# A change to a kernel

A Trainium2 kernel in raw Bass. Each change is traced through the code before it is run; then its result is given, and at the end why.

## The inputs

From the reference program:

~~~python
D_MODEL = 1024
BATCH = 1
SEQ = 256
DEPTH = 2
CHUNK = 64
EPS = 1e-6
N_BRANCHES = 2
D_CONV = D_MODEL
CONV_KERNEL = 31
D_POOL = D_MODEL
POOL_WINDOWS = (2, 4, 8, 16)
N_POOL_GROUPS = len(POOL_WINDOWS)
POOL_GROUP = D_POOL // N_POOL_GROUPS
D_IN = 2 * D_CONV + D_POOL + N_BRANCHES * D_MODEL
N_MOD = 6
PEER_HEADS = 8
PEER_NKEYS = 128
PEER_EXPERTS = PEER_NKEYS * PEER_NKEYS
PEER_DKEY = 256
PEER_DHALF = PEER_DKEY // 2
PEER_TOPK = 16
PEER_BLOCK = 128
kernel_name = "hybrid_gated_conv_pool_peer_encoder"
_drawn_inputs = setup_inputs
def setup_inputs(seed: int = 0) -> dict:
    key = jax.random.key(seed)
    ks = jax.random.split(key, 24)
    f32 = jnp.float32
    L, D = DEPTH, D_MODEL
    nrm = lambda k, shape, s: jax.random.normal(k, shape, f32) * s
    return {
        "x": nrm(ks[0], (BATCH, SEQ, D), 1.0),
        "c": nrm(ks[1], (BATCH, D), 1.0),
        "ada_w": nrm(ks[2], (L, D, N_MOD * D), 0.5 * D ** -0.5),
        "ada_b": nrm(ks[3], (L, N_MOD * D), 0.02),
        "norm1_g": 1.0 + nrm(ks[4], (L, D), 0.05),
        "w_in": nrm(ks[5], (L, D, D_IN), D ** -0.5),
        "b_in": nrm(ks[6], (L, D_IN), 0.02),
        "conv_w": nrm(ks[7], (L, CONV_KERNEL, D_CONV), CONV_KERNEL ** -0.5),
        "conv_b": nrm(ks[8], (L, D_CONV), 0.02),
        "conv_ln_g": 1.0 + nrm(ks[9], (L, D_CONV), 0.05),
        "conv_ln_b": nrm(ks[10], (L, D_CONV), 0.02),
        "w_conv_out": nrm(ks[11], (L, D_CONV, D), D_CONV ** -0.5),
        "pool_w": nrm(ks[12], (L, N_POOL_GROUPS, POOL_GROUP, POOL_GROUP), POOL_GROUP ** -0.5),
        "pool_scale": 0.5 + nrm(ks[13], (L, D_POOL), 0.1),
        "w_out": nrm(ks[14], (L, D, D), D ** -0.5),
        "b_out": nrm(ks[15], (L, D), 0.02),
        "norm2_g": 1.0 + nrm(ks[16], (L, D), 0.05),
        "peer_wq": nrm(ks[17], (L, D, PEER_HEADS * PEER_DKEY), D ** -0.5),
        "peer_keys": nrm(ks[18], (L, PEER_HEADS, 2, PEER_NKEYS, PEER_DHALF), PEER_DHALF ** -0.5),
        "peer_u": nrm(ks[19], (L, PEER_EXPERTS, D), D ** -0.5),
        "peer_v": nrm(ks[20], (L, PEER_EXPERTS, D), 1.0),
        "final_g": 1.0 + nrm(ks[21], (D,), 0.05),
    }
def setup_inputs(seed=0):
    import zlib
    import numpy as np
    out = dict(_drawn_inputs(seed))
    spreads = {}
    factors = {'b_in': 3.423, 'conv_b': 2.781, 'conv_ln_b': 3.377}
    for name, (base, spread) in spreads.items():
        noise = np.random.default_rng([zlib.crc32(name.encode()), seed]).standard_normal(out[name].shape)
        drawn = base * np.exp(spread * noise) if base else spread * noise
        out[name] = __import__('jax').numpy.asarray(drawn.astype(out[name].dtype))
    for name, factor in factors.items():
        out[name] = (out[name] * factor).astype(out[name].dtype)
    return out
~~~

## The kernel

This version passes the check below. Parts that the changes do not touch are left out, as marked.

~~~python
import numpy as np
import concourse.bass as bass
from concourse import mybir
from concourse.alu_op_type import AluOpType as ALU
from contextlib import ExitStack
F32 = mybir.dt.float32
F32R = mybir.dt.float32r
U32 = mybir.dt.uint32
ACT = mybir.ActivationFunctionType
AX = mybir.AxisListType
P = 128
D = 1024
T = 256
DEPTH = 2
KD = D // P
KP = 3
KV = KD - KP
TT = T // P
TAPS = 31
PADC = TAPS - 1
WINDOWS = (2, 4, 8, 16)
PADP = 16
HEADS = 8
HP = 2 * HEADS
NKEYS = 128
TOPK = 16
CHUNKS = NKEYS
EPS = 1e-6
NEG = -3.0e38
SLOTS = 4
SLOT = 2048
SEC = 1024
NB = SEC // SLOTS
CPS = 2
CSEC = SLOTS * CPS
USECS = CHUNKS // CSEC
N_ADA, N_IN = 6, 5
S_ADA01 = 0
S_X = 2
S_IN2 = 5
S_ADA3 = 8
S_ADA4 = 9
S_CO = 10
S_OUT = 11
S_Y = 12
S_Q1 = 14
S_U = 15
S_V = S_U + USECS
N_SEC = S_V + USECS
W_IN, W_CO, W_OUT, W_Q, N_W = 0, 16, 24, 32, 48
def place(n):
    if n < W_CO:
        p = n // 2
        return (S_X, p) if p < 2 else (S_X + 1, p - 2) if p < 6 else (S_X + 2, p - 4)
    if n < W_Q:
        return (S_CO if n < W_OUT else S_OUT), n % 8 // 2
    if n < W_Q + KD:
        return S_Y + (n - W_Q) // 4, n % 4 // 2
    return S_Q1, n % 8 // 2
V_N1, V_BIN, V_CB, V_LG, V_LB, V_PS, V_BO, V_N2 = 0, 8, 48, 56, 64, 72, 80, 88
ROWS_A = 96
V_ADAB, V_C, V_FG = ROWS_A, ROWS_A + 48, ROWS_A + 56
ROWS_B = 64
NVEC = ROWS_A + ROWS_B
M_SH1, M_SC1, M_G1, M_SH2, M_SC2, M_G2 = (KD * i for i in range(6))
TG = 4
NTG = T // TG
TB = 4
def build(nc, x, c, ada_w, ada_b, norm1_g, w_in, b_in, conv_w, conv_b, conv_ln_g, conv_ln_b, w_conv_out,
          pool_w, pool_scale, w_out, b_out, norm2_g, peer_wq, peer_keys, peer_u, peer_v, final_g, out):
    ctx = ExitStack()
    with ctx:
        def sb(name, shape, dt=F32, stack=ctx):
            return stack.enter_context(nc.sbuf_tensor(name, shape, dt))
        def sem(name):
            return ctx.enter_context(nc.semaphore(name))
        ring = sb("ring", [P, SLOTS, SLOT])
        x_t = sb("x_t", [P, KD, T])
        ident = sb("ident", [P, P])
        mean_w = sb("mean_w", [P, P])
# ... lines 81 to 94 left out
        ps = ctx.enter_context(nc.psum_tensor("ps", [P, 8, 512], F32))
        def tile(j):
            return ps[:, j % 4, 0:T]
        def co_tile(j):
            return ps[:, 4 + j % 2, 0:T]
        def pair(j):
            return ps[:, j // 2, (j % 2) * T:(j % 2 + 1) * T]
        def weight_tile(s, j):
            return ring[:, s, :].rearrange("p (k n) -> p k n", k=KD)[:, :, (j % 2) * P:(j % 2 + 1) * P]
        def by_group(v):
            return v.rearrange("p (k n) -> p k n", k=KD)
# ... lines 106 to 111 left out
        u_pad = sb("u_pad", [P, KD, PADC + T], stack=mix)
        conv = sb("conv", [P, KD, T], stack=mix)
        p_pad = sb("p_pad", [P, KD, PADP + T], stack=mix)
        y_parts = ExitStack()
        y_hi = sb("y_hi", [P, KD, T], F32R, stack=y_parts)
        y_lo = sb("y_lo", [P, KD, T], F32R, stack=y_parts)
        y_parts.close()
        win_a = sb("win_a", [P, KD, PADP + T], stack=mix)
        win_b = sb("win_b", [P, KD, PADP + T], stack=mix)
        gate_a, gate_b, q_t = gates_q[:, 0:KD, :], gates_q[:, KD:2 * KD, :], gates_q
        pool_out = sb("pool_out", [P, KD, T], stack=mix)
        val_y = sb("val_y", [P, KD, T], stack=mix)
        keys_n = scaled[:, :, :].rearrange("p k (a n) -> p (k a) n", a=2)
        xn = val_y
        tap_p = scaled[:, 0:2 * KP, :].rearrange("p (b k) t -> p b k t", b=2)
        ada_acc = pool_out[:, :, :].rearrange("p (b k) t -> p b (k t)", b=2)
        ada_acc2 = u_pad[:, :, :].rearrange("p k t -> p (k t)")[:, 0:2 * SEC].rearrange("p (b n) -> p b n", b=2)
        pw = sb("pw", [P, KD, 2 * P], stack=mix)
        cw_n = sb("cw_n", [124, 2, P], stack=mix)
        cw = sb("cw", [P, 2 * 124], stack=mix)
        root = sb("root", [P, T], stack=mix)
        rs = sb("rs", [P, T], stack=mix)
        rows = sb("rows", [P, 2 * DEPTH, P], stack=mix)
        mix.close()
        gs = sb("gs", [P, CHUNKS * T])
        idx_t = sb("idx_t", [P, 3, T])
        part = ExitStack()
        h_hi = sb("h_hi", [P, KD, T], F32R, stack=part)
        h_lo = sb("h_lo", [P, KD, T], F32R, stack=part)
# ... lines 141 to 146 left out
        R0 = 96 * T
        def tail(at, n, dt=F32):
            v = gs[:, R0 + at:R0 + at + n]
            return v if dt is F32 else v.bitcast(dt)
# ... lines 151 to 171 left out
        ring_full = [sem(f"ring_full{s}") for s in range(SLOTS)]
        slot_read = [sem(f"slot_read{s}") for s in range(SLOTS)]
# ... lines 174 to 188 left out
        ada_mm = sem("ada_mm")
# ... lines 190 to 194 left out
        tap_added = sem("tap_added")
# ... lines 196 to 205 left out
        h_ready = sem("h_ready")
        x_sum = sem("x_sum")
        x_lo_ready = sem("x_lo_ready")
        z_out = sem("z_out")
        conv_ready = sem("conv_ready")
        cen_mm = sem("cen_mm")
# ... lines 212 to 245 left out
        def kview(w):
            return w.rearrange("l (k p) n -> l p k n", p=P)
        ada_v, in_v, co_v, wo_v, wq_v = (kview(w) for w in (ada_w, w_in, w_conv_out, w_out, peer_wq))
# ... lines 249 to 251 left out
        pw_v = pool_w.rearrange("l g (k p) d -> l p (g k) d", p=P)
        def slot_done(eng, s, l, section, i=0):
            eng.wait_ge(slot_read[s], (l * N_SEC + i) + (section + 2))
        passed = sem("passed")
        def wait_alone(eng, semaphore, value):
            eng.wait_ge(semaphore, value)
            eng.sem_inc(passed, 1)
        block = ctx.enter_context(nc.Block())
        @block.sync
        def _(sp):
            sp.dma_start(val_y[:, :, :].rearrange("p (a k) t -> p a (k t)", a=TT),
                         x[0].rearrange("(a p) d -> p a d", p=P)).then_inc(x_in, 16)
            def load(l, first, i, s, dst, src):
                sp.wait_ge(slot_read[s], (l * N_SEC + i) + (first + 1))
                sp.dma_start(dst, src).then_inc(ring_full[s], 16)
            def stream(l, first, count, source):
                with sp.Fori(0, count) as i:
                    for s in range(SLOTS):
                        load(l, first, i, s, *source(i, s))
            def columns(l, w):
                return lambda i, s: (ring[:, s, :].rearrange("p (k n) -> p k n", k=KD),
                                     w[l, :, :, bass.ds(i * SEC + s * NB, NB)])
            def experts(l, w):
                return lambda i, s: (ring[:, s, :].rearrange("p (c d) -> p c d", c=CPS),
                                     w[l, :, bass.ds(i * CSEC + s * CPS, CPS), :])
            with sp.Fori(0, DEPTH) as l:
                def mixed(first, count, w, sixth):
                    with sp.Fori(0, count) as i:
                        for s in range(SLOTS):
                            src, at = (w, 0) if s < 2 else (ada_v, sixth * SEC)
                            load(l, first, i, s, ring[:, s, :].rearrange("p (k n) -> p k n", k=KD),
                                 src[l, :, :, bass.ds(i * (2 * NB) + (at + s % 2 * NB), NB)])
                def plain(first, w, section):
                    for s in range(SLOTS):
                        load(l, first, 0, s, *columns(l, w)(section, s))
                stream(l, S_ADA01, 2, columns(l, ada_v))
                for i, slots in enumerate((((in_v, 0), (in_v, 1), (ada_v, 8), (ada_v, 9)),
                                           tuple((in_v, b) for b in range(2, 6)),
                                           ((ada_v, 10), (ada_v, 11), (in_v, 6), (in_v, 7)))):
                    for s, (w, b) in enumerate(slots):
                        load(l, S_X + i, 0, s, ring[:, s, :].rearrange("p (k n) -> p k n", k=KD),
                             w[l, :, :, b * NB:(b + 1) * NB])
                with sp.Fori(0, 3) as i:
                    for s in range(SLOTS):
                        load(l, S_IN2, i, s, *columns(l, in_v)(i + 2, s))
                plain(S_ADA3, ada_v, 3)
                plain(S_ADA4, ada_v, 4)
                plain(S_CO, co_v, 0)
                plain(S_OUT, wo_v, 0)
                mixed(S_Y, 2, wq_v, 5)
                plain(S_Q1, wq_v, 1)
                stream(l, S_U, USECS, experts(l, u_v))
                stream(l, S_V, USECS, experts(l, v_v))
            sp.wait_ge(fin_ready, 2)
            sp.dma_start(out[0].rearrange("(a p) d -> p a d", p=P), o_sb).then_inc(out_done, 16)
            sp.wait_ge(out_done, 16)
        @block.gpsimd
        def _(pool):
            pool.memset(ident[:, :], 0.0)
            pool.memset(mean_w[:, :], 1.0 / D)
            pool.memset(eps[:, :], EPS)
            pool.memset(ones[:, :], 1.0)
# ... lines 314 to 320 left out
            with pool.Fori(0, DEPTH) as l:
# ... lines 322 to 324 left out
                pool.tensor_tensor(xn[:, :, :], x_t[:, :, :], rs[:, :].unsqueeze(1).broadcast_to([P, KD, T]),
                                   ALU.mult).then_inc(xn_ready, 1)
                wait_alone(pool, tap_ready, l * TAPS + 1)
                for tap in range(1, TAPS):
                    pool.wait_ge(tap_ready, l * TAPS + (tap + 1))
                    pool.tensor_tensor(conv[:, KV:KD, :], conv[:, KV:KD, :], tap_p[:, tap % 2, :, :],
                                       ALU.add).then_inc(tap_added, 1)
                    pool.drain()
                wait_alone(pool, z_out, l * (N_IN * KD) + (4 + 3 * KD))
                pool.drain()
                def window(dst, src, g, lo, shift):
                    k = 2 * g
                    end = PADP + T
                    pool.tensor_tensor(dst[:, k:KD, lo:end], src[:, k:KD, lo:end],
                                       src[:, k:KD, lo - shift:end - shift], ALU.add)
                    pool.drain()
# ... lines 341 to 363 left out
                with pool.Fori(0, NTG // TB) as i:
# ... lines 365 to 367 left out
                    for n in range(TB):
# ... lines 369 to 375 left out
                        pool.tensor_scalar(hot1[:, n % 2, TG - 1, :], iota[:, :], own_p[:, 0, t:t + 1],
                                           own_p[:, 1, t:t + 1], ALU.is_equal, ALU.mult).then_inc(hot1_last, 1)
        @block.scalar
        def _(act):
            for l in range(DEPTH):
                at = 0
                for w, n in ((norm1_g, 8), (b_in, 40), (conv_b, 8), (conv_ln_g, 8), (conv_ln_b, 8),
                             (pool_scale, 8), (b_out, 8), (norm2_g, 8)):
                    act.dma_start(rows[at:at + n, 2 * l, :], w[l].rearrange("(r p) -> r p", p=P)).then_inc(rows_in, 16)
                    at += n
                act.dma_start(rows[0:48, 2 * l + 1, :], ada_b[l].rearrange("(r p) -> r p", p=P)).then_inc(rows_in, 16)
# ... lines 387 to 394 left out
            def norm_root(l, n, per):
                act.activation(sq[:, :, :], x_t[:, :, :], ACT.Square).then_inc(sq_ready, 1)
                act.wait_ge(mean_mm, l * per + n)
                act.activation(root[:, :], ps[:, 6, 0:T], ACT.Sqrt, bias=eps[:, 0:1]).then_inc(root_ready, 1)
            def tap_product(l, tap):
                if tap == 0:
                    act.wait_ge(glu_ready, l * KD + KD)
                for k in range(KV, KD if tap < TAPS else KV):
# ... lines 403 to 405 left out
                    else:
                        if k == KV and tap > 2:
                            act.wait_ge(tap_added, l * (TAPS - 1) + (tap - 2))
                        last = act.activation(tap_p[:, tap % 2, k - KV, :], u, ACT.Copy, scale=w)
                    if k == KD - 1:
                        last.then_inc(tap_ready, 1)
            def square(l, j):
                act.wait_ge(x_sum, l * KD + (j + 1))
                act.activation(sq[:, j, :], x_t[:, j, :], ACT.Square).then_inc(sq2_ready, 1)
            def round_w(l, n):
                section, s = place(n)
                if n % 2 == 0:
                    act.wait_ge(ring_full[s], l * (N_SEC * 16) + (section + 1) * 16)
                act.wait_ge(part_mm, l * N_W + (n + 1))
                act.activation(by_group(st_hi[:, n % 2, :]), weight_tile(s, n), ACT.Copy).then_inc(w_hi, 1)
            with act.Fori(0, DEPTH) as l:
# ... lines 422 to 433 left out
                                   scale=amp[:, 0, k:k + 1]).then_inc(h_hi_ready, 1)
                round_w(l, 0)
                act.wait_ge(h_ready, l * KD + KD)
                for i, (dst, func) in enumerate(((val_y, ACT.Identity), (sq, ACT.Sigmoid), (p_pad, ACT.Identity),
                                                 (gate_a, ACT.Sigmoid), (gate_b, ACT.Sigmoid))):
                    for j in range(KD):
                        n = i * KD + j
                        if n < W_CO:
                            if n + 1 < W_CO:
                                round_w(l, n + 1)
                            act.wait_ge(part_mm, l * N_W + (n + 3))
                        elif j % 2 == 0:
                            slot_done(act, j // 2, l, S_IN2 + i - 2)
                        o = dst[:, j, PADP:PADP + T] if i == 2 else dst[:, j, :]
                        act.activation(o, tile(j), func,
                                       bias=lv[:, V_BIN + n:V_BIN + n + 1]).then_inc(z_out, 1)
                        if n >= W_CO:
                            for tap in (2 * (n - W_CO), 2 * (n - W_CO) + 1):
                                tap_product(l, tap)
                for k in range(KD):
                    act.wait_ge(cen_ready, l * KD + (k + 1))
                    act.activation(sq[:, k, :], conv[:, k, :], ACT.Square).then_inc(sqc_ready, 1)
                round_w(l, W_CO)
                act.wait_ge(mean_mm, l * 3 + 2)
                act.activation(root[:, :], ps[:, 6, 0:T], ACT.Sqrt, bias=eps[:, 0:1]).then_inc(root_ready, 1)
                for k in range(KD):
                    act.wait_ge(scaled_ready, l * (2 * KD) + (k + 1))
                    act.activation(conv[:, k, :], scaled[:, k, :], ACT.Silu, bias=lv[:, V_LB + k:V_LB + k + 1],
                                   scale=lv[:, V_LG + k:V_LG + k + 1]).then_inc(conv_act, 1)
                for n in range(W_CO + 1, W_OUT + 1):
# ... lines 464 to 481 left out
                for j in range(HP):
                    if j + 1 < HP:
                        round_w(l, W_Q + j + 1)
                    act.wait_ge(part_mm, l * N_W + (W_Q + j + 3))
                    act.activation(q_t[:, j, :], tile(j), ACT.Copy).then_inc(q_out, 1)
                act.wait_ge(score_mm, l * TT + 2)
                act.activation(scores[:, HP * P:2 * HP * P].rearrange("p (b n) -> p b n", n=512),
                               ps[:, 4:8, :], ACT.Copy).then_inc(score_a, 1)
                def round_u(sec, n):
                    sec, n = sec + n // CSEC, n % CSEC
                    cc, b = sec * CSEC + n, n % 2
                    if b == 0:
                        act.wait_ge(ut_mm, (l * (CHUNKS // 2) + sec * (CSEC // 2)) + (n // 2 + 1))
                    else:
                        slot_done(act, n // CPS, l, S_U, sec)
                    act.wait_ge(s_mm, (l * CHUNKS + cc) + 1)
                    act.activation(st_hi[:, b, :].rearrange("p (a n) -> p a n", a=2),
                                   ps[:, 2 * b:2 * b + 2, :], ACT.Copy).then_inc(ut_hi, 1)
                def gelu(cc, b):
                    act.wait_ge(s_mm, (l * CHUNKS + cc) + 3)
                    act.activation(gs[:, bass.ds(cc * T, T)], ps[:, 4 + b, 0:T], ACT.Gelu).then_inc(s_act, 1)
                def u_section(i, last=False):
                    for n in range(CSEC):
                        if not (last and n == CSEC - 1):
                            round_u(i, n + 1)
                        gelu(i * CSEC + n, n % 2)
# ... lines 508 to 525 left out
                with act.Fori(0, USECS) as i:
                    for n in range(CSEC):
                        b = n % 2
                        if n % CPS == 0:
                            act.wait_ge(ring_full[n // CPS], (l * N_SEC + i) * 16 + (S_V + 1) * 16)
                        act.wait_ge(pv_mm, (l * CHUNKS + i * CSEC) + (n + 1))
                        act.activation(st_hi[:, b, :], ring[:, n // CPS, b * D:(b + 1) * D], ACT.Copy)
# ... lines 533 to 541 left out
        def _(dve):
# ... lines 543 to 551 left out
            def norm_scale(l, n, gain):
                dve.wait_ge(root_ready, n)
                dve.reciprocal(rs[:, :], root[:, :])
                dve.drain()
                for k in range(KD):
                    dve.scalar_tensor_tensor(scaled[:, k, :], x_t[:, k, :], gain(k), rs[:, :], ALU.mult,
                                             ALU.mult).then_inc(scaled_ready, 1)
            wait_alone(dve, c_ready, 1)
            with dve.Fori(0, DEPTH) as l:
                dve.wait_ge(x_ready, l + 1)
                dve.tensor_copy(lv[:, :], vecs[:, bass.ds(l * NVEC, NVEC)])
                dve.memset(u_pad[:, :, 0:PADC], 0.0)
                def ada_steps(section, s, dst, ks=range(KD)):
                    o = dst.rearrange("p (s n) -> p s n", s=2)
                    for k in ks:
                        w = ring[:, s:s + 2, k * NB:(k + 1) * NB]
                        if k == 0:
                            dve.wait_ge(ring_full[s], l * (N_SEC * 16) + (section + 1) * 16)
                            dve.wait_ge(ring_full[s + 1], l * (N_SEC * 16) + (section + 1) * 16)
                            last = dve.tensor_scalar(o, w, c_act[:, 0:1], None, ALU.mult)
                        else:
                            dve.drain()
                            last = dve.scalar_tensor_tensor(o, w, c_act[:, k:k + 1], o, ALU.mult, ALU.add)
                        if k == KD - 1:
                            last.then_inc(slot_read[s], 1)
                            dve.drain().then_inc(slot_read[s + 1], 1)
                            dve.drain().then_inc(ada_part, 1)
                def ada_half(a, q):
                    acc = ada_acc2[:, a - 4, :] if a >= 4 else ada_acc[:, a % 2, :]
                    return acc[:, q * 2 * NB:(q + 1) * 2 * NB]
                def ada_between(n, at, section, s, dst):
                    if at <= n < at + 4:
                        ada_steps(section, s, dst, (2 * (n - at), 2 * (n - at) + 1))
                def rest_w(n):
                    section, s = place(n)
                    dve.wait_ge(w_hi, l * N_W + (n + 1))
                    dve.tensor_tensor(by_group(st_lo[:, n % 2, :]), weight_tile(s, n),
                                      by_group(st_hi[:, n % 2, :]).bitcast(F32),
                                      ALU.subtract).then_inc(slot_read[s] if n % 2 else w_lo, 1)
                def take_mod(a0, a1):
                    dve.wait_ge(ada_mm, l * (2 * N_ADA) + 2 * a1)
                    dve.tensor_tensor(mod[:, a0 * KD:a1 * KD], ps[:, 7, a0 * KD:a1 * KD],
                                      lv[:, V_ADAB + a0 * KD:V_ADAB + a1 * KD], ALU.add)
                    dve.drain()
                ada_steps(S_ADA01, 0, ada_half(0, 0))
# ... lines 597 to 604 left out
                take_mod(0, 2)
                dve.scalar_tensor_tensor(amp[:, 0, :], mod[:, M_SC1:M_SC1 + KD], 1.0, lv[:, V_N1:V_N1 + KD], ALU.add,
                                         ALU.mult).then_inc(mod_ready, 1)
                dve.drain()
                dve.wait_ge(xn_ready, l + 1)
                for k in range(KD):
                    dve.tensor_scalar(h[:, k, :], xn[:, k, :], amp[:, 0, k:k + 1],
                                      mod[:, M_SH1 + k:M_SH1 + k + 1], ALU.mult, ALU.add).then_inc(h_ready, 1)
                dve.drain()
                for k in range(KD):
                    dve.wait_ge(h_hi_ready, l * (2 * KD) + (k + 1))
                    last = dve.tensor_tensor(h_lo[:, k, :], h[:, k, :], h_hi[:, k, :].bitcast(F32), ALU.subtract)
                last.then_inc(x_lo_ready, 1)
                for n in range(W_CO):
                    rest_w(n)
                    ada_between(n, 1, S_X, 2, ada_half(2, 0))
                    ada_between(n, 9, S_X + 2, 0, ada_half(2, 1))
                for j in range(KD):
                    dve.wait_ge(z_out, l * (N_IN * KD) + (4 + KD + j + 1))
                    dve.tensor_tensor(u_pad[:, j, PADC:PADC + T], val_y[:, j, :], sq[:, j, :], ALU.mult).then_inc(glu_ready, 1)
                dve.drain()
                for k in range(KV):
                    dve.tensor_scalar(conv[:, k, :], u_pad[:, k, 0:T], cw[:, k:k + 1],
                                      lv[:, V_CB + k:V_CB + k + 1], ALU.mult, ALU.add)
                with dve.Fori(1, TAPS - 1) as tap:
                    dve.drain()
                    for k in range(KV):
                        dve.scalar_tensor_tensor(conv[:, k, :], u_pad[:, k, bass.ds(tap, T)],
                                                 cw[:, bass.ds(tap * KD + k, 1)], conv[:, k, :], ALU.mult, ALU.add)
                dve.drain()
                for k in range(KV):
                    dve.scalar_tensor_tensor(conv[:, k, :], u_pad[:, k, TAPS - 1:TAPS - 1 + T],
                                             cw[:, (TAPS - 1) * KD + k:(TAPS - 1) * KD + k + 1], conv[:, k, :],
                                             ALU.mult, ALU.add).then_inc(conv_ready, 1)
                for section, a in ((S_ADA3, 3), (S_ADA4, 4)):
                    for q in range(2):
                        ada_steps(section, 2 * q, ada_half(a, q))
                dve.wait_ge(cen_mm, l + 1)
                for k in range(KD):
                    dve.tensor_tensor(conv[:, k, :], conv[:, k, :], ps[:, 5, 0:T], ALU.subtract).then_inc(cen_ready, 1)
                dve.wait_ge(root_ready, l * 3 + 2)
                dve.reciprocal(rs[:, :], root[:, :])
                dve.drain()
                for k in range(KD):
                    dve.tensor_tensor(scaled[:, k, :], conv[:, k, :], rs[:, :], ALU.mult).then_inc(scaled_ready, 1)
                rest_w(W_CO)
                for k in range(KD):
                    dve.wait_ge(conv_act, l * KD + (k + 1))
                    dve.tensor_copy(h_hi[:, k, :], conv[:, k, :]).then_inc(x_hi_ready, 1)
                dve.drain()
                dve.tensor_tensor(h_lo[:, :, :], conv[:, :, :], h_hi[:, :, :].bitcast(F32), ALU.subtract).then_inc(x_lo_ready, 1)
                for j in range(KD):
                    if j % 2 == 0:
                        dve.wait_ge(pool_mm, l * (KD // 2) + (j // 2 + 1))
                    dve.scalar_tensor_tensor(pool_out[:, j, :], pair(j),
                                             lv[:, V_PS + j:V_PS + j + 1], gate_b[:, j, :], ALU.mult,
                                             ALU.mult).then_inc(pool_ready, 1)
                for j in range(KD):
                    if j + 1 < KD:
                        rest_w(W_CO + j + 1)
                    dve.wait_ge(part_mm, l * N_W + (W_CO + j + 3))
                    dve.tensor_tensor(val_y[:, j, :], co_tile(j), gate_a[:, j, :], ALU.mult).then_inc(y_out, 1)
                    dve.drain()
                    dve.tensor_tensor(val_y[:, j, :], val_y[:, j, :], pool_out[:, j, :], ALU.add)
# ... lines 669 to 676 left out
                dve.scalar_tensor_tensor(amp[:, 1, :], mod[:, M_SC2:M_SC2 + KD], 1.0, lv[:, V_N2:V_N2 + KD],
                                         ALU.add, ALU.mult).then_inc(mod_ready, 1)
                for j in range(KD):
                    if j + 1 < KD:
                        rest_w(W_OUT + j + 1)
                    dve.wait_ge(res_ready, l * KD + (j + 1))
                    dve.tensor_tensor(x_t[:, j, :], x_t[:, j, :], scaled[:, j, :], ALU.add).then_inc(x_sum, 1)
                norm_scale(l, l * 3 + 3, lambda k: amp[:, 1, k:k + 1])
                for k in range(KD):
# ... lines 686 to 698 left out
                def rest_u(cc, b):
                    dve.wait_ge(ut_hi, (l * CHUNKS + cc) + 3)
                    dve.tensor_tensor(st_lo[:, b, :].rearrange("p (a n) -> p a n", a=2), ps[:, 2 * b:2 * b + 2, :],
                                      st_hi[:, b, :].bitcast(F32).rearrange("p (a n) -> p a n", a=2),
                                      ALU.subtract).then_inc(ut_lo, 1)
                def top16(values, spare, n_idx):
                    dve.max(best_v[:, 0:8], values)
                    dve.drain()
                    dve.match_replace(out=spare, in_to_replace=best_v[:, 0:8], in_values=values, imm_value=NEG)
                    dve.max_index(n_idx[:, 0:8], best_v[:, 0:8], values)
                    dve.drain()
                    dve.max(best_v[:, 8:16], spare)
                    dve.drain()
                    dve.max_index(n_idx[:, 8:16], best_v[:, 8:16], spare)
                    dve.drain()
# ... lines 714 to 765 left out
                dve.tensor_tensor(picks[:, T:2 * T].rearrange("p (g k) -> p g k", **by_head),
                                  expo.rearrange("p (g k) -> p g k", **by_head),
                                  total_r.unsqueeze(2).broadcast_to([P, TT * HEADS, TOPK]), ALU.mult).then_inc(picks_ready, 1)
                with dve.Fori(0, CSEC // 2) as i:
                    for n in range(2):
# ... lines 771 to 774 left out
                with dve.Fori(12, USECS) as i:
                    for n in range(CSEC):
                        rest_u(i * CSEC + n, n % 2)
                def own_rows(first, n):
                    dve.drain()
                    dve.tensor_copy(own[:, :, 0:n], idx_t[:, 0:2, bass.ds(first, n)])
                    dve.drain()
                def hot_rows(n):
                    for k in range(TG - 1):
                        t = n * TG + k
                        last = dve.tensor_scalar(hot1[:, n % 2, k, :], iota[:, :], own[:, 0, t:t + 1],
                                                 own[:, 1, t:t + 1], ALU.is_equal, ALU.mult)
                    last.then_inc(hot1_ready, 1)
                def weigh(g, b):
                    dve.wait_ge(w_mm, (l * NTG + g) + 3)
                    acts = gs[:, :].rearrange("p (c t) -> p t c", t=T)[:, bass.ds(g * TG, TG), :]
                    dve.tensor_tensor(acts, acts, ps[:, b, :].rearrange("p (t c) -> p t c", t=TG),
                                      ALU.mult).then_inc(w_used, 1)
                own_rows(0, 2 * TG)
                dve.wait_ge(s_act, l * CHUNKS + (CHUNKS + 2))
# ... lines 795 to 807 left out
                with dve.Fori(0, USECS) as i:
                    for n in range(CSEC):
# ... lines 810 to 813 left out
                        if b == CPS - 1:
                            v.then_inc(slot_read[n // CPS], 1)
                        dve.tensor_tensor(p_lo[:, b, :], gs[:, bass.ds(i * (CSEC * T) + n * T, T)],
                                          p_hi[:, b, :].bitcast(F32), ALU.subtract).then_inc(v_lo_ready, 1)
# ... lines 818 to 828 left out
        def _(pe):
# ... lines 830 to 839 left out
                last = pe.transpose(ps[:, 2 * l + 1, 0:ROWS_B], rows[0:ROWS_B, 2 * l + 1, :], ident[0:ROWS_B, 0:ROWS_B])
            last.then_inc(start_mm, 1)
            pe.wait_ge(x_in, 16)
            xin = val_y[:, :, :].rearrange("p (a k) t -> p a (k t)", a=TT)
            def to_channels(src):
                for k in range(KD):
                    for a in range(TT):
                        last = pe.transpose(ps[:, 4 + k // 2, (k % 2) * T + a * P:(k % 2) * T + (a + 1) * P],
                                            src[:, a, k * P:(k + 1) * P], ident[:, :])
                return last
            to_channels(xin).then_inc(start_mm, 1)
            pe.wait_ge(c_ready, 1)
            def mean_of(src, bank, before=lambda k: None):
                for k in range(KD):
                    before(k)
                    last = pe.matmul(ps[:, bank, 0:T], mean_w[:, :], src[:, k, :], start=(k == 0), stop=(k == KD - 1))
                return last
            def section(l, first, i, src, before):
                for j in range(KD):
                    s, half = j // 2, j % 2
                    if half == 0:
                        pe.wait_ge(ring_full[s], (l * N_SEC + i) * 16 + (first + 1) * 16)
                    before(j)
                    for k in range(KD):
                        last = pe.matmul(tile(j), ring[:, s, k * NB + half * P:k * NB + (half + 1) * P],
                                         src[:, k, :], start=(k == 0), stop=(k == KD - 1))
                    if half:
                        last.then_inc(slot_read[s], 1)
            def ada_sum(l, a):
                acc = ada_acc2[:, a - 4, :] if a >= 4 else ada_acc[:, a % 2, :]
                for q in range(2):
                    pe.wait_ge(ada_part, l * (2 * N_ADA) + (2 * a + q + 1))
                    for j in range(q * KD // 2, (q + 1) * KD // 2):
                        last = pe.matmul(ps[:, 7, a * KD + j:a * KD + j + 1], acc[:, j * P:(j + 1) * P], ones[:, 0:1],
                                         start=True, stop=True)
                    last.then_inc(ada_mm, 1)
            def split_tile(l, n, before=None, x_hi=h_hi, x_lo=h_lo, out=None):
                b, (section, s) = n % 2, place(n)
                out = tile(n) if out is None else out
                pe.wait_ge(w_hi, l * N_W + (n + 1))
                if before:
                    before()
                for k in range(KD):
                    pe.matmul(out, st_hi[:, b, k * P:(k + 1) * P], x_hi[:, k, :], start=(k == 0), stop=False)
                if b:
                    slot_done(pe, s, l, section)
                else:
                    pe.wait_ge(w_lo, l * (N_W // 2) + (n // 2 + 1))
                for k in range(KD):
                    pe.matmul(out, st_lo[:, b, k * P:(k + 1) * P], x_hi[:, k, :], start=False, stop=False)
                pe.wait_ge(x_lo_ready, l * 4 + (1 if n < W_CO else 2 if n < W_OUT else 3 if n < W_Q else 4))
                for k in range(KD):
                    last = pe.matmul(out, st_hi[:, b, k * P:(k + 1) * P], x_lo[:, k, :], start=False,
                                     stop=(k == KD - 1))
                last.then_inc(part_mm, 1)
            with pe.Fori(0, DEPTH) as l:
                pe.wait_ge(sq_ready, l + 1)
                mean_of(sq, 6).then_inc(mean_mm, 1)
                pe.wait_ge(small_in, l * (5 * 16) + 5 * 16)
                for j in range(HP):
                    pe.transpose(ps[:, j // 4, (j % 4) * P:(j % 4 + 1) * P], keys_n[:, j, :], ident[:, :])
                for i in range(2):
                    last = pe.transpose(ps[:, 4, i * 124:(i + 1) * 124], cw_n[:, i, :], ident[0:124, 0:124])
                last.then_inc(setup_mm, 1)
                ada_sum(l, 0)
                ada_sum(l, 1)
                pe.wait_ge(setup_ready, l + 1)
                pe.wait_ge(h_hi_ready, l * (2 * KD) + KD)
                for n in range(W_CO):
                    split_tile(l, n, lambda: pe.wait_ge(z_out, l * (N_IN * KD) + (n + 1)))
                ada_sum(l, 2)
                wait_alone(pe, h_ready, l * KD + KD)
                with pe.Fori(0, N_IN - 2) as i:
                    section(l, S_IN2, i, h, lambda j: pe.wait_ge(z_out, (l * (N_IN * KD) + i * KD) + (2 * KD + j + 1)))
                mean_of(conv, 5, lambda k: pe.wait_ge(*((conv_ready, l * KV + (k + 1)) if k < KV else
                                                        (tap_added, (l + 1) * (TAPS - 1))))).then_inc(cen_mm, 1)
                ada_sum(l, 3)
                mean_of(sq, 6, lambda k: pe.wait_ge(sqc_ready, l * KD + (k + 1))).then_inc(mean_mm, 1)
                ada_sum(l, 4)
                pe.wait_ge(pooled_ready, l + 1)
                pe.wait_ge(z_out, l * (N_IN * KD) + (N_IN * KD + 4))
                for j in range(KD):
                    g, half = j // 2, j % 2
                    for k in range(2):
                        last = pe.matmul(pair(j),
                                         pw[:, 2 * g + k, half * P:(half + 1) * P],
                                         (win_a, win_b)[g % 2][:, 2 * g + k, PADP:PADP + T],
                                         start=(k == 0), stop=(k == 1))
                    if half:
                        last.then_inc(pool_mm, 1)
                pe.wait_ge(x_hi_ready, l * (2 * KD) + KD)
                def bank_of(sem_, n, banks):
                    return (lambda: pe.wait_ge(sem_, l * KD + (n % KD - banks + 1))) if n % KD >= banks else None
                for n in range(W_CO, W_OUT):
                    split_tile(l, n, bank_of(y_out, n, 2), out=co_tile(n))
# ... lines 935 to 938 left out
                pe.wait_ge(sum_ready, l + 1)
                pe.matmul(ps[:, 6, 0:T], mean_w[:, :], sq[:, 0, :], start=True, stop=True).then_inc(mean_mm, 1)
                pe.wait_ge(h_hi_ready, l * (2 * KD) + 2 * KD)
                for n in range(HP):
                    split_tile(l, W_Q + n, (lambda: pe.wait_ge(q_out, l * HP + (n - 3))) if n >= 4 else None)
                pe.wait_ge(mod_ready, l * 3 + 2)
                ada_sum(l, 5)
# ... lines 946 to 954 left out
                def turn_u(sec, n):
                    sec, n = sec + n // CSEC, n % CSEC
                    cc, b, s = sec * CSEC + n, n % 2, n // CPS
                    if n % CPS == 0:
                        pe.wait_ge(ring_full[s], (l * N_SEC + sec) * 16 + (S_U + 1) * 16)
                    pe.wait_ge(ut_hi, (l * CHUNKS + cc) + 1)
                    pe.wait_ge(ut_lo, (l * CHUNKS + cc) + 1)
                    for k in range(KD):
                        last = pe.transpose(ps[:, 2 * b + k // 4, (k % 4) * P:(k % 4 + 1) * P],
                                            ring[:, s, b * D + k * P:b * D + (k + 1) * P], ident[:, :])
                    last.then_inc(slot_read[s] if b == CPS - 1 else ut_mm, 1)
                def use_u(sec, n):
                    cc, b = sec * CSEC + n, n % 2
                    o = ps[:, 4 + b, 0:T]
                    pe.wait_ge(s_act, (l * CHUNKS + cc) + 1)
                    pe.wait_ge(ut_hi, (l * CHUNKS + cc) + 3)
                    for k in range(KD):
                        pe.matmul(o, st_hi[:, b, k * P:(k + 1) * P], h_hi[:, k, :], start=(k == 0), stop=False)
                        pe.matmul(o, st_hi[:, b, k * P:(k + 1) * P], h_lo[:, k, :], start=False, stop=False)
                    pe.wait_ge(ut_lo, (l * CHUNKS + cc) + 3)
                    for k in range(KD):
                        last = pe.matmul(o, st_lo[:, b, k * P:(k + 1) * P], h_hi[:, k, :], start=False, stop=(k == KD - 1))
                    last.then_inc(s_mm, 1)
                def u_section(i, last=False):
                    for n in range(CSEC):
                        if not (last and n == CSEC - 1):
                            turn_u(i, n + 1)
                        use_u(i, n)
# ... lines 983 to 1005 left out
                pe.wait_ge(w_used, l * NTG + (NTG + 2))
                def v_section(i, first=False, final=False):
                    for n in range(CSEC):
                        b = n % 2
# ... lines 1010 to 1031 left out
            pe.wait_ge(sq_ready, DEPTH + 1)
            mean_of(sq, 6).then_inc(mean_mm, 1)
            for k in range(KD):
                pe.wait_ge(scaled_ready, DEPTH * 2 * KD + k + 1)
# ... lines 1036 to 1039 left out
_INS = ["x", "c", "ada_w", "ada_b", "norm1_g", "w_in", "b_in", "conv_w", "conv_b", "conv_ln_g", "conv_ln_b",
        "w_conv_out", "pool_w", "pool_scale", "w_out", "b_out", "norm2_g", "peer_wq", "peer_keys", "peer_u",
        "peer_v", "final_g"]
def kernel(**inputs):
# ... lines 1044 to 1047 left out
    for name in _INS:
        a = np.ascontiguousarray(inputs[name])
        arrays[f"in_{name}"] = a
        args.append(nc.dram_tensor(f"in_{name}", a.shape, mybir.dt.from_np(a.dtype), kind="ExternalInput").ap())
    args.append(nc.dram_tensor("out_x", (1, T, D), F32, kind="ExternalOutput").ap())
# ... lines 1053 to 1056 left out
~~~

## The check

Each version is built for the chip and then run in the instruction-level simulator with its race detector on. The run must end, and the outputs must be finite and agree with the reference within bounds. A version can fail by a data race, a semaphore race, a deadlock, NaN or inf, wrong values, a read of memory that it has not written, or a refusal by the build. The simulator fills memory that was never written with NaN and refuses most reads of bytes that still belong to an earlier tile.

## Change 1, to the kernel above

~~~diff
--- before.py
+++ after.py
@@ -37,9 +37,6 @@
 N_ADA, N_IN = 6, 5
 S_ADA01 = 0
 S_X = 2
-S_IN2 = 5
-S_ADA3 = 8
-S_ADA4 = 9
 S_CO = 10
 S_OUT = 11
 S_Y = 12
@@ -48,10 +45,18 @@
 S_V = S_U + USECS
 N_SEC = S_V + USECS
 W_IN, W_CO, W_OUT, W_Q, N_W = 0, 16, 24, 32, 48
+X_SECTIONS = ((("in", 0), ("in", 1), ("ada", 8), ("ada", 9)),
+              (("in", 2), ("in", 3), ("in", 4), ("in", 5)),
+              (("ada", 10), ("ada", 11), ("in", 6), ("in", 7)),
+              (("in", 8), ("in", 9), ("ada", 12), ("ada", 13)),
+              (("in", 10), ("in", 11), ("in", 12), ("in", 13)),
+              (("ada", 14), ("ada", 15), ("in", 14), ("in", 15)),
+              (("in", 16), ("in", 17), ("ada", 16), ("ada", 17)),
+              (("in", 18), ("in", 19), ("ada", 18), ("ada", 19)))
+X_PLACE = {block: (S_X + i, s) for i, slots in enumerate(X_SECTIONS) for s, block in enumerate(slots)}
 def place(n):
     if n < W_CO:
-        p = n // 2
-        return (S_X, p) if p < 2 else (S_X + 1, p - 2) if p < 6 else (S_X + 2, p - 4)
+        return X_PLACE["in", n // 2]
     if n < W_Q:
         return (S_CO if n < W_OUT else S_OUT), n % 8 // 2
     if n < W_Q + KD:
@@ -285,17 +290,11 @@
                     for s in range(SLOTS):
                         load(l, first, 0, s, *columns(l, w)(section, s))
                 stream(l, S_ADA01, 2, columns(l, ada_v))
-                for i, slots in enumerate((((in_v, 0), (in_v, 1), (ada_v, 8), (ada_v, 9)),
-                                           tuple((in_v, b) for b in range(2, 6)),
-                                           ((ada_v, 10), (ada_v, 11), (in_v, 6), (in_v, 7)))):
-                    for s, (w, b) in enumerate(slots):
+                for i, slots in enumerate(X_SECTIONS):
+                    for s, (which, b) in enumerate(slots):
+                        w = in_v if which == "in" else ada_v
                         load(l, S_X + i, 0, s, ring[:, s, :].rearrange("p (k n) -> p k n", k=KD),
                              w[l, :, :, b * NB:(b + 1) * NB])
-                with sp.Fori(0, 3) as i:
-                    for s in range(SLOTS):
-                        load(l, S_IN2, i, s, *columns(l, in_v)(i + 2, s))
-                plain(S_ADA3, ada_v, 3)
-                plain(S_ADA4, ada_v, 4)
                 plain(S_CO, co_v, 0)
                 plain(S_OUT, wo_v, 0)
                 mixed(S_Y, 2, wq_v, 5)
@@ -443,7 +442,8 @@
                                 round_w(l, n + 1)
                             act.wait_ge(part_mm, l * N_W + (n + 3))
                         elif j % 2 == 0:
-                            slot_done(act, j // 2, l, S_IN2 + i - 2)
+                            section, s = X_PLACE["in", n // 2]
+                            slot_done(act, s, l, section)
                         o = dst[:, j, PADP:PADP + T] if i == 2 else dst[:, j, :]
                         act.activation(o, tile(j), func,
                                        bias=lv[:, V_BIN + n:V_BIN + n + 1]).then_inc(z_out, 1)
@@ -617,8 +617,8 @@
                 last.then_inc(x_lo_ready, 1)
                 for n in range(W_CO):
                     rest_w(n)
-                    ada_between(n, 1, S_X, 2, ada_half(2, 0))
-                    ada_between(n, 9, S_X + 2, 0, ada_half(2, 1))
+                    ada_between(n, 1, *X_PLACE["ada", 8], ada_half(2, 0))
+                    ada_between(n, 9, *X_PLACE["ada", 10], ada_half(2, 1))
                 for j in range(KD):
                     dve.wait_ge(z_out, l * (N_IN * KD) + (4 + KD + j + 1))
                     dve.tensor_tensor(u_pad[:, j, PADC:PADC + T], val_y[:, j, :], sq[:, j, :], ALU.mult).then_inc(glu_ready, 1)
@@ -626,19 +626,20 @@
                 for k in range(KV):
                     dve.tensor_scalar(conv[:, k, :], u_pad[:, k, 0:T], cw[:, k:k + 1],
                                       lv[:, V_CB + k:V_CB + k + 1], ALU.mult, ALU.add)
-                with dve.Fori(1, TAPS - 1) as tap:
-                    dve.drain()
-                    for k in range(KV):
-                        dve.scalar_tensor_tensor(conv[:, k, :], u_pad[:, k, bass.ds(tap, T)],
-                                                 cw[:, bass.ds(tap * KD + k, 1)], conv[:, k, :], ALU.mult, ALU.add)
+                for first, end, a, q in ((1, 6, 3, 0), (6, 14, 3, 1), (14, 22, 4, 0), (22, 26, 4, 1),
+                                         (26, TAPS - 1, None, None)):
+                    with dve.Fori(first, end) as tap:
+                        dve.drain()
+                        for k in range(KV):
+                            dve.scalar_tensor_tensor(conv[:, k, :], u_pad[:, k, bass.ds(tap, T)],
+                                                     cw[:, bass.ds(tap * KD + k, 1)], conv[:, k, :], ALU.mult, ALU.add)
+                    if a:
+                        ada_steps(*X_PLACE["ada", 4 * a + 2 * q], ada_half(a, q))
                 dve.drain()
                 for k in range(KV):
                     dve.scalar_tensor_tensor(conv[:, k, :], u_pad[:, k, TAPS - 1:TAPS - 1 + T],
                                              cw[:, (TAPS - 1) * KD + k:(TAPS - 1) * KD + k + 1], conv[:, k, :],
                                              ALU.mult, ALU.add).then_inc(conv_ready, 1)
-                for section, a in ((S_ADA3, 3), (S_ADA4, 4)):
-                    for q in range(2):
-                        ada_steps(section, 2 * q, ada_half(a, q))
                 dve.wait_ge(cen_mm, l + 1)
                 for k in range(KD):
                     dve.tensor_tensor(conv[:, k, :], conv[:, k, :], ps[:, 5, 0:T], ALU.subtract).then_inc(cen_ready, 1)
@@ -849,22 +850,12 @@
                 return last
             to_channels(xin).then_inc(start_mm, 1)
             pe.wait_ge(c_ready, 1)
-            def mean_of(src, bank, before=lambda k: None):
+            def mean_of(src, bank, before=lambda k: None, first=0):
                 for k in range(KD):
                     before(k)
-                    last = pe.matmul(ps[:, bank, 0:T], mean_w[:, :], src[:, k, :], start=(k == 0), stop=(k == KD - 1))
+                    last = pe.matmul(ps[:, bank, 0:T], mean_w[:, :], src[:, (first + k) % KD, :], start=(k == 0),
+                                     stop=(k == KD - 1))
                 return last
-            def section(l, first, i, src, before):
-                for j in range(KD):
-                    s, half = j // 2, j % 2
-                    if half == 0:
-                        pe.wait_ge(ring_full[s], (l * N_SEC + i) * 16 + (first + 1) * 16)
-                    before(j)
-                    for k in range(KD):
-                        last = pe.matmul(tile(j), ring[:, s, k * NB + half * P:k * NB + (half + 1) * P],
-                                         src[:, k, :], start=(k == 0), stop=(k == KD - 1))
-                    if half:
-                        last.then_inc(slot_read[s], 1)
             def ada_sum(l, a):
                 acc = ada_acc2[:, a - 4, :] if a >= 4 else ada_acc[:, a % 2, :]
                 for q in range(2):
@@ -908,11 +899,19 @@
                 for n in range(W_CO):
                     split_tile(l, n, lambda: pe.wait_ge(z_out, l * (N_IN * KD) + (n + 1)))
                 ada_sum(l, 2)
-                wait_alone(pe, h_ready, l * KD + KD)
-                with pe.Fori(0, N_IN - 2) as i:
-                    section(l, S_IN2, i, h, lambda j: pe.wait_ge(z_out, (l * (N_IN * KD) + i * KD) + (2 * KD + j + 1)))
-                mean_of(conv, 5, lambda k: pe.wait_ge(*((conv_ready, l * KV + (k + 1)) if k < KV else
-                                                        (tap_added, (l + 1) * (TAPS - 1))))).then_inc(cen_mm, 1)
+                pe.wait_ge(h_ready, l * KD + KD)
+                for n in range(W_CO, N_IN * KD):
+                    section, s = X_PLACE["in", n // 2]
+                    if n % 2 == 0:
+                        pe.wait_ge(ring_full[s], l * (N_SEC * 16) + (section + 1) * 16)
+                    pe.wait_ge(z_out, l * (N_IN * KD) + (n + 1))
+                    for k in range(KD):
+                        at = k * NB + n % 2 * P
+                        last = pe.matmul(tile(n), ring[:, s, at:at + P], h[:, k, :], start=(k == 0), stop=(k == KD - 1))
+                    if n % 2:
+                        last.then_inc(slot_read[s], 1)
+                pe.wait_ge(tap_added, l * (TAPS - 1) + (TAPS - 1))
+                mean_of(conv, 5, lambda k: k < KP or pe.wait_ge(conv_ready, l * KV + (k - KP + 1)), KV).then_inc(cen_mm, 1)
                 ada_sum(l, 3)
                 mean_of(sq, 6, lambda k: pe.wait_ge(sqc_ready, l * KD + (k + 1))).then_inc(mean_mm, 1)
                 ada_sum(l, 4)
~~~

### Trace

1. The hunks in order.
   - Constants: S_IN2, S_ADA3 and S_ADA4 go. `X_SECTIONS` (eight rows) and `X_PLACE` arrive, and `place` uses them.
   - SP: loads for sections 2 to 9 come from the table.
   - ACT: the `slot_done` section and slot for tiles n >= 16.
   - DVE: `ada_between` arguments; the tap loop is cut in five with `ada_steps` for a=3 and a=4 between pieces; the old trailing ada loop goes. Touched: ring, `pool_out`, `ada_acc2`, `slot_read`, `ada_part`.
   - PE: `mean_of` gains `first`; `section` goes; a static loop covers n = 16..39; the mean over conv starts at channel block 5. Touched: banks 0..3 and 5, `slot_read`, `h_ready`, `tap_added`, `conv_ready`.

2. Section numbers. Eight rows from S_X = 2 end at 9, and S_CO is 10, so N_SEC is unchanged. Blocks in 0..19 and ada 8..19 total 32 = 8 x 4, each once. `place(0)` gives (2,0), `place(4)` gives (3,0), and `place(12)` gives block 6 at (4,2), as in the old formula. Ada 8 is (2,2) and ada 10 is (4,0), matching the old arguments. This part closes.

3. Column content. For `X_PLACE["ada", 4 * a + 2 * q]`, a=3,q=0 gives block 12 at (5,2); a=3,q=1 gives 14 at (7,0); a=4,q=0 gives 16 at (8,2); a=4,q=1 gives 18 at (9,2). Each has its partner in s+1. Block 12 starts at column 3072, which is ada section 3. Right data, right half.

4. Can the ring deadlock? Slots 2,3 of section 6 (in 12,13) need ada 12,13 read by DVE after tap 5. DVE reaches that point once `z_out` covers 16 tiles, which needs blocks in 0..7 and ada 8..11. Ada 14,15 (section 7, slots 0,1) need PE to finish in 10,11, tiles 20..23. Those need ACT evacuations through tile 19, whose tap products wait on `glu_ready` (given before the taps) and on Pool's `tap_added`. Neither waits for the DVE tap loop. Ada 16,17 need in 14,15 read by PE, and these follow in 12,13. Ada 18,19 follow DVE's own read of ada 16,17. No cycle.

5. Does `slot_read` count? Each load waits for `(l * N_SEC + i) + (first + 1)`, and each of sections 2 to 9 gives one increment per slot: PE or DVE's `rest_w` at odd n, or DVE's `ada_steps` at k = 7. ACT's wait for in 10 at (6,0) wants l*N_SEC + 8. DVE's ada 14 release may raise slot 0 to 9 before ACT looks, but 9 can come only after 8, since the ada load waits for 8 and DVE waits for `ring_full`. The threshold keeps its meaning.

6. PE waits. For n = 16, `ring_full[0]` is wanted at (5+1)*16 plus the layer base, and `z_out` at l*40 + 17; DVE's and Pool's waits on it carry an offset of 4, so this frees tile 12, the earlier holder of bank 0. For n = 39, `z_out` is 40, freeing tile 35 in bank 3. `tile(n)` equals the old `tile(j)` because 8 is a multiple of 4. `h_ready` still waits for all eight blocks; only the `passed` increment goes.

7. Mean order. With first = 5, blocks run 5,6,7,0,..,4. Pool's blocks are covered by `tap_added` at l*30 + 30. For k = 3 the wait is `conv_ready` l*5 + 1 with block 0; for k = 7 it is l*5 + 5 with block 4. `start` is on the first issued matmul and `stop` on the last, a single group in bank 5. Closed.

8. Accumulator of a=3. `ada_half(3, q)` is `ada_acc[:, 1, :]`, blocks 4..7 of `pool_out`. Its previous reader, `ada_sum(l, 1)`, is done before `take_mod(0, 2)` passes its `ada_mm` wait. The printed `pool_out` product comes after `pool_mm`, later on DVE. Closed.

9. Accumulator of a=4: is its memory free in the middle of the convolution? `acc = ada_acc2[:, a - 4, :] if a >= 4`, and `ada_acc2 = u_pad[:, :, :].rearrange("p k t -> p (k t)")[:, 0:2 * SEC]`. So it is `u_pad` itself, the input of the taps. One channel block there is PADC + T = 286 elements.
   - q=0 writes elements 0..511: block 0 whole (0..285) and block 1 positions 0..225.
   - It runs after the loop (14, 22), so taps 0..21 have read `u_pad`.
   - The next loop, (22, 26), reads `u_pad[:, k, bass.ds(tap, T)]` for k = 0..4. At tap 22, block 0 reads positions 22..277, all overwritten; block 1 reads 22..277, of which 22..225 are overwritten.
   - q=1 then writes 512..1023: block 1 positions 226..285, block 2 whole (572..857), block 3 positions 0..165. Taps 26..29 and the final tap 30 read these.

10. Could anything restore `u_pad` in between? The GLU product is written once, before the taps, and the memset of the padding is at the layer start. No printed line rewrites it. The removed block ran both a=4 halves after tap 30, when the five DVE blocks no longer needed `u_pad`; that order is what is lost.

11. Is it a race instead? Writer and later readers are both DVE. `ada_steps` drains between steps and twice at its end, and each tap iteration opens with `dve.drain()`, so the order is fixed. ACT's tap products read blocks 5..7 (`range(KV, KD ...)`, the body partly left out), while the a=4 accumulator ends in block 3. The first a=4 write overlaps tap 21's reads of blocks 0 and 1, which were issued several instructions earlier on the same queue; the Trainium skill describes VectorE's queue as strict FIFO. The bytes are written, finite and inside the tensor, so neither NaN nor an unwritten read follows.

12. Size of the error. Accumulator entries are sums of eight terms of c_act times weights of scale 0.5/32, a few hundredths, replacing gated activations of order a few tenths or more. Channel blocks 0 and most of 1 lose about 9 of 31 taps; block 2 and part of 3 lose 5 of 31. The LayerNorm statistics, the residual and the expert choice all inherit this. That is far beyond rounding.

13. Weighing. The ring schedule, counts, PSUM banks and mean order hold. The one fault is that `ada_half(4, q)` overwrites `u_pad` while the later taps still read it, on every schedule and in both layers. The run is expected to end with finite outputs that disagree with the reference.

Verdict before the run: it gives wrong values (chance of passing: 3 in 100).

### Result

The version failed with a data race.

~~~text
RaceCondition: Single-core race (core 0)
WRITE(u_pad) without proper synchronization with prior op READ(u_pad) which is DVE instruction #222, but this WRITE is only synchronized with DVE instructions through #221.
Prior Instruction I-2753 : DVE TensorScalarPtr out=[dt.float32@conv_set:[[2048, 128], [1, 256]]] in=[dt.float32@u_pad_set:R[DVE_tmp_2756][[2288, 128], [1, 256]], dt.float32@cw_set:R[DVE_tmp_2762][[248, 128], [1, 1]], dt.float32@conv_set:[[2048, 128], [1, 256]]] op0=AluOpType.mult reverse0=False op1=AluOpType.add reverse1=False apply_transpose=False is_tensor_scalar_addr=False is_scalar_tensor_tensor=True is_tensor_tensor_scan=False negate_second_output=False 
Current Instruction I-2822 : DVE TensorScalarPtr wait:S[ring_full3]>=R[DVE_tmp_2818] out=[dt.float32@u_pad_set:[[2288, 128], [1, 512]]] in=[dt.float32@ring_set+4096:[[8192, 128], [2048, 2], [1, 256]], dt.float32@c_act_set:[[8, 128], [1, 1]]] op0=AluOpType.mult reverse0=False op1=AluOpType.bypass reverse1=False apply_transpose=False is_tensor_scalar_addr=False is_scalar_tensor_tensor=False is_tensor_tensor_scan=False negate_second_output=False 
~~~

## Trying a fix

Step 9 found the clobber. I-2822, waiting on ring_full3, is the a=4, q=0 first product, writing 512 elements of u_pad; I-2753, DVE #222, is a tap read of it on conv block 0. DVE is ordered only through #221, so step 11's ordering claim fails.

~~~diff
--- before.py
+++ after.py
@@ -578,5 +578,5 @@
                             dve.drain().then_inc(ada_part, 1)
                 def ada_half(a, q):
-                    acc = ada_acc2[:, a - 4, :] if a >= 4 else ada_acc[:, a % 2, :]
+                    acc = ada_acc2[:, a - 4, :] if a >= 5 else ada_acc[:, a % 2, :]
                     return acc[:, q * 2 * NB:(q + 1) * 2 * NB]
                 def ada_between(n, at, section, s, dst):
@@ -635,4 +635,6 @@
                                                      cw[:, bass.ds(tap * KD + k, 1)], conv[:, k, :], ALU.mult, ALU.add)
                     if a:
+                        if a == 4 and q == 0:
+                            dve.wait_ge(ada_mm, l * (2 * N_ADA) + 6)
                         ada_steps(*X_PLACE["ada", 4 * a + 2 * q], ada_half(a, q))
                 dve.drain()
@@ -858,5 +860,5 @@
                 return last
             def ada_sum(l, a):
-                acc = ada_acc2[:, a - 4, :] if a >= 4 else ada_acc[:, a % 2, :]
+                acc = ada_acc2[:, a - 4, :] if a >= 5 else ada_acc[:, a % 2, :]
                 for q in range(2):
                     pe.wait_ge(ada_part, l * (2 * N_ADA) + (2 * a + q + 1))
~~~

The a=4 sums move to blocks 0 to 3 of pool_out, leaving u_pad whole for the taps. The wait for 6 on ada_mm covers PE's reads of a=2, which need nothing later from DVE. PE runs ada_sum(l, 4) before the first pool_mm, so the pool_out products come after its reads. The a=5 half keeps its place. The remaining risk is a left-out line that uses those blocks, or another fault behind the first. Chance of passing: 86 in 100.

The patched version passed the check.

The run confirms that the moved a=4 accumulator and the wait for 6 on `ada_mm` pass the check; the patched version was not run on a chip. The patch cures the fault. By the printed code the wait repeats an order that the ring already gives: the first a=4 write waits for section 8 in slots 2 and 3, whose loads wait until PE has read in 14 and in 15, and PE issues those matmuls after `ada_sum(l, 2)`. What mends the fault is the move out of `u_pad`. No run tested the patch without the wait. The other place to mend is after tap 30, behind a drain, at the cost of the a=4 interleaving.

## Why change 1 failed

The rule, from the message: queue position alone does not order a DVE write behind a DVE read. Before the change, a=4 was written after all taps, behind the drains of the a=3 steps. The overwrite of inputs for taps 22..30 would, by the code, spoil a chip's result too. Whether the undrained pair alone bites there is not run.

The trace in hindsight. Step 11 went wrong. It named the pair, "overlaps tap 21's reads of blocks 0 and 1", then closed it with "the Trainium skill describes VectorE's queue as strict FIFO". FIFO is issue order. The skill's VectorE page warns that the per-op drain does not make a same-engine read-after-write safe, and the kernel places explicit drains. The drains cited sit elsewhere: at the top of each trip, in the `else` of `ada_steps` and after its last step. Listing the instructions from tap 21's `k = 0` to the first a=4 write gives four more tap instructions, for blocks 1..4, and no drain, so the printed code showed it.

Step 9's "so taps 0..21 have read `u_pad`" rests on the same assumption for tap 21. Otherwise steps 9, 10 and 12 hold. The overwrite they describe is real in the failing version, though no run reached its comparison of values; the patched version lacks it. Step 13 called it the one fault and expected the run to end, while the race detector stops at the write itself.

To carry over. When a step is moved in behind a loop whose drain stands at the top of the trip, check that a drain, or a wait that covers those reads, separates the last trip's reads from the step's first write to the same buffer. Check too whether later trips still need those bytes.
